# A change to a kernel

A Trainium2 kernel in raw Bass. Each change is traced through the code before it is run; then its result is given, and at the end why.

## The inputs

From the reference program:

~~~python
D_MODEL = 1024
BATCH = 1
SEQ = 256
DEPTH = 2
D_MIX = D_MODEL
SSD_INNER = D_MIX // 2
SSD_HEAD_DIM = 64
SSD_HEADS = SSD_INNER // SSD_HEAD_DIM
SSD_GROUPS = 2
SSD_STATE = 128
SSD_CONV = 4
SSD_CHUNK = 128
SSD_XBC = SSD_INNER + 2 * SSD_GROUPS * SSD_STATE
POOL_WIDTH = D_MIX // 4
POOL_GROUPS = 4
POOL_GROUP_DIM = POOL_WIDTH // POOL_GROUPS
ATTN_WIDTH = D_MIX - SSD_INNER - POOL_WIDTH
ATTN_HEAD_DIM = 64
ATTN_HEADS = ATTN_WIDTH // ATTN_HEAD_DIM
ROPE_DIM = ATTN_HEAD_DIM // 4
ROPE_THETA = 500000.0
MOBA_BLOCK = 256
MOBA_TOPK = 3
MOBA_QCHUNK = 64
D_FF = 2816
RMS_EPS = 1e-6
OFF_Z = 0
OFF_XBC = OFF_Z + SSD_INNER
OFF_DT = OFF_XBC + SSD_XBC
OFF_POOL = OFF_DT + SSD_HEADS
OFF_Q = OFF_POOL + POOL_WIDTH
OFF_K = OFF_Q + ATTN_WIDTH
OFF_V = OFF_K + ATTN_WIDTH
IN_COLS = OFF_V + ATTN_WIDTH
GRID_W = 64
CTX_LEN = 256
HEAD_DIM = 64
N_HEADS_A = 8
N_KV_A = 2
N_HEADS_B = 8
N_KV_B = 2
G_A = N_HEADS_A // N_KV_A
G_B = N_HEADS_B // N_KV_B
QA = N_HEADS_A * HEAD_DIM
def setup_inputs(seed=0):
    out = dict(first_inputs(seed))
    for name, value in second_inputs(seed + 1).items():
        if name != "x":
            out[name + "_2"] = value
    return out
def setup_inputs(seed=0):
    import zlib
    import numpy as np
    out = dict(_drawn_inputs(seed))
    spreads = {}
    factors = {'conv_b': 4.274,
     'ctx_2': 6.201,
     'ada_b_2': 4.182,
     'norm1_g_2': 3.318,
     'norm2_g_2': 3.616,
     'qnorm_a_2': 8.0,
     'knorm_a_2': 8.0,
     'qnorm_b_2': 8.0,
     'knorm_b_2': 8.0,
     'sink_b_2': 8.0}
    for name, (base, spread) in spreads.items():
        noise = np.random.default_rng([zlib.crc32(name.encode()), seed]).standard_normal(out[name].shape)
        drawn = base * np.exp(spread * noise) if base else spread * noise
        out[name] = jnp.asarray(drawn.astype(out[name].dtype))
    for name, factor in factors.items():
        out[name] = (out[name] * factor).astype(out[name].dtype)
    return out
~~~

## The kernel

This version passes the check below. Parts that the changes do not touch are left out, as marked.

~~~python
from contextlib import ExitStack, contextmanager
import numpy as np
import concourse.bass as bass
from concourse import mybir
F32 = mybir.dt.float32
F32R = mybir.dt.float32r
ACT = mybir.ActivationFunctionType
ALU = mybir.AluOpType
AX = mybir.AxisListType.X
P = 128
S = 256
NT = S // P
D = 1024
KD = D // P
DEPTH = 2
# ... lines 16 to 18 left out
FC = 256
FB = FC // P
N1 = F1 // FC
NX = FE // FC
NM = NE * NX
GC = 512
PIECE = 2048
# ... lines 26 to 28 left out
OFF_XBC, OFF_DT, OFF_U, OFF_Q, OFF_K, OFF_V = 512, 1536, 1544, 1800, 2056, 2312
# ... lines 30 to 42 left out
PER_TURN = {'act_ff1': {'a_done': 2,
             'a_free': 2,
# ... lines 45 to 50 left out
 'act_ff2': {'a_done': 2,
             'a_free': 2,
# ... lines 53 to 58 left out
 'act_ffn': {'a_done': 2,
             'a_free': 2,
# ... lines 61 to 66 left out
 'dve_ff1': {'ada_bias0': 16,
# ... lines 68 to 72 left out
             'hi': 6,
# ... lines 74 to 76 left out
 'dve_ff2': {'ada_bias0': 16,
# ... lines 78 to 82 left out
             'hi': 6,
# ... lines 84 to 86 left out
 'dve_ffn': {'hi': 6, 'ht_hi': 2, 'sg0': 2, 'sg1': 2},
# ... lines 88 to 109 left out
    def loop(self, engine, label, turns, start=0):
        before = dict(self.count)
# ... lines 112 to 115 left out
        per = {k: v - before.get(k, 0) for k, v in self.count.items() if v != before.get(k, 0)}
# ... lines 117 to 121 left out
    of = {"W": iter([(r, j) for r in range(NWIDE) for j in range(NX)]), "M": iter([(MID, j) for j in range(NX)]),
          "N": iter([(r, j) for r in range(TALL, LAST) for j in range(NX)]), "L": iter([(LAST, j) for j in range(NX)])}
    order = [next(of[kind]) for kind in kinds]
# ... lines 125 to 147 left out
def build(nc, T, out, mods, kept):
    ctx = ExitStack()
    with ctx:
# ... lines 151 to 158 left out
        sem = Sems()
        raw = sb("raw", [P, 3, PIECE])
        a_hi, a_lo = sb("a_hi", [P, 2, 2, PIECE], F32R), sb("a_lo", [P, 2, 2, PIECE], F32R)
# ... lines 162 to 169 left out
        sg = sb("sg", [P, NT, FC])
        hb = sb("hb", [P, NT, FC])
# ... lines 172 to 188 left out
        def over(name, at, shape, dt=F32):
# ... lines 190 to 232 left out
        crow = [raw[0:1, 2, c * GC:(c + 1) * GC] for c in range(2)]
# ... lines 234 to 289 left out
        before, count_to = rpart(0, P), rpart(P, P)
# ... lines 291 to 295 left out
        above, of_rank, times_id = rpart(432, NE, NE), rpart(496, NE, NE), rpart(560, NE, NE)
        by_expert, by_rank = rpart(624, 4, NE), rpart(656, 4, NE)
        sorted_by = rpart(688, 4, NE, NE)
        slot_gate = rpart(944, 8)
        twice = rpart(952, NT, 2, P // 2)
        onehot = [arena[:, ARENA - i * SLOTS - SLOTS:ARENA - i * SLOTS] for i in range(2)]
        assert e_at // 4 + 2 * SLOTS <= ARENA
        yc_hi, yc_lo = xg_hi[:, :, 0:P], xg_lo[:, :, 0:P]
        a2_hi, a2_lo, b2 = x_lo[:, :, 0:P], x_lo[:, :, P:2 * P], x_hi[:, :, 0:P]
        y2_hi, y2_lo = (x[:].rearrange("p k s -> p (k s)").rearrange("p (i n) -> p i n", n=D) for x in (x_hi, x_lo))
        onehot2 = [h[:].rearrange("p b s -> p (b s)")[:, 0:S] for h in (ht_hi, ht_lo)]
        BH = P // 2
        down_hi, down_lo = (d_hi, e_hi), (d_lo, e_lo)
        raws = [raw[:, 0, :], raw[:, 1, :], raw[:, 2, :], xn[:].rearrange("p t n -> p (t n)")]
        def tall(r):
            i = r - TALL
            return CAPS[i], slice(OFFS[i], OFFS[i] + CAPS[i])
        def summed(r):
            return P if r == LAST else CAPS[r - TALL]
        def banks_of(c):
            return 4 + c % 2, 5 - c % 2
        CONV_UNITS = [1024, 2048, 0, 1536, 2560, 512]
        def pair_of(p):
            return p // 8, p // 4 % 2, p % 4
        PAIRS = 16
        def heads_of(p):
            y, t, g = pair_of(p)
            return slice(t * 16 + y * 8 + 2 * g, t * 16 + y * 8 + 2 * g + 2)
        def values_of(u):
            return u // 4, u // 2 % 2, u % 2, (4 if u >= 14 else 6) + u % 2
        def out_of(n, half=None):
            y, t = n // 2, n % 2
            g0, ng = (0, 4) if half is None else (2 * half, 2)
            return slice(4 * y + g0, 4 * y + g0 + ng), slice(t * P, (t + 1) * P), slice(g0 * P, (g0 + ng) * P)
        XT = ((6, 7, 0, 1), (2, 3, 6, 7))
        def turned_x(t, k):
            return psum[:, XT[t][k // 2], (k % 2) * P:(k % 2) * P + P]
        block = ctx.enter_context(nc.Block())
        def colsof(row):
            return row.rearrange("(k p) -> p k", p=P)
        def kview(w):
            return w.rearrange("(k p) n -> p k n", p=P)
        IN_UNITS = [(OFF_DT, 8), (1024, 512), (512, 512), (OFF_U, 512), (OFF_K, 512), (0, 512)]
        @block.sync
        def _(sp):
            seen = Seen()
            def piece(j, src, dst, free=None):
                free = free or f"split{j}"
                sp.wait_ge(sem[free], seen(free))
                sp.sem_inc(sem["past_wait"], 1)
                sp.dma_start(dst, src).then_inc(sem[f"raw{j}"], 16)
            def plain(w, c0, n):
                v = kview(w)
                for j in range(2):
                    dst = raw[:, j, 0:4 * n].rearrange("p (k n) -> p k n", n=n)
                    piece(j, v[:, 4 * j:4 * j + 4, bass.ds(c0, n)], dst)
            def gate_up(wg, wu, c0, free=None):
                for j, w in enumerate((wg, wu)):
                    piece(j, kview(w)[:, :, bass.ds(c0, FC)],
                          raw[:, j, :].rearrange("p (k n) -> p k n", n=FC), free and f"{free}{j}")
            def down(wd, c0):
                piece(2, wd[bass.ds(c0, FC), :].rearrange("(b p) n -> p b n", p=P),
                      raw[:, 2, :].rearrange("p (b n) -> p b n", n=D))
            def ffn(label, wg, wu, wd, after, ada=None, loaded=False, halved=False, free=None):
                if halved:
                    for j in range(2):
                        sp.wait_ge(sem[f"split{j}"], seen(f"split{j}"))
                        for i, w in enumerate((wg, wu)):
                            sp.dma_start(raw[:, j, i * D:(i + 1) * D].rearrange("p (k n) -> p k n", n=FC),
# ... lines 365 to 370 stand in the diff
                            seen(f"split{j}")
                    gate_up(wg, wu, FC)
                if ada is None:
                    with seen.loop(sp, label, N1 - 2) as i:
                        gate_up(wg, wu, i * FC + 2 * FC)
# ... lines 376 to 381 stand in the diff
                    sp.sem_inc(sem["past_wait"], 1)
                    with seen.loop(sp, label, 4) as i:
                        for q in range(2):
                            sp.wait_ge(sem[f"ada_acc{q}"], seen(f"ada_acc{q}"))
# ... lines 386 to 396 stand in the diff
                after[1]()
            def layer(l):
                W = {k: T[k][l] for k in ("ff1_w_gate", "ff1_w_up", "ff1_w_down", "w_in", "w_out",
                                          "ff2_w_gate", "ff2_w_up", "ff2_w_down")}
                ffn("sp_ff1", W["ff1_w_gate"], W["ff1_w_up"], W["ff1_w_down"],
                    [lambda: plain(W["w_in"], *IN_UNITS[0]), lambda: plain(W["w_in"], *IN_UNITS[1])],
                    ada=(T["ada_w_2"][l], 0, 1), loaded=l > 0, halved=l == 0)
                for u in IN_UNITS[2:]:
                    plain(W["w_in"], *u)
                plain(W["w_out"], 0, GC)
                for c in range(2):
                    for j in range(2):
                        piece(j, kview(T["ada_w_2"][0])[:, 4 * j:4 * j + 4, bass.ds(l * D + c * GC, GC)],
                              raw[:, j, :].rearrange("p (k n) -> p k n", n=GC), f"ctx_used{j}" if c else None)
                seen("xt_psum", 4 * NT if l == 0 else 8 * NT + 7)
                sp.wait_ge(sem["xt_psum"], seen("xt_psum"))
                sp.sem_inc(sem["past_wait"], 1)
                for j in range(2):
                    sp.dma_start(wo_raw[:, j, :].rearrange("p (k n) -> p k n", n=GC),
                                 kview(W["w_out"])[:, 4 * j:4 * j + 4, GC:2 * GC]).then_inc(sem["last_in"], 16)
                if l + 1 < DEPTH:
                    first = [lambda: gate_up(T["ff1_w_gate"][l + 1], T["ff1_w_up"][l + 1], 0),
                             lambda: gate_up(T["ff1_w_gate"][l + 1], T["ff1_w_up"][l + 1], FC)]
                else:
                    first = [lambda: plain(T["attn_w_in_2"][0], 0, GC), lambda: plain(T["attn_w_in_2"][0], GC, GC)]
                ffn("sp_ff2", W["ff2_w_gate"], W["ff2_w_up"], W["ff2_w_down"], first, ada=(T["ada_w_2"][l], 1, 2), free="ctx_used")
            sp.dma_start(res[:], T["x"][0].rearrange("(t p) n -> p t n", p=P)).then_inc(sem["x_in"], 16)
            for l in range(DEPTH):
                layer(l)
            wi = T["attn_w_in_2"][0]
            plain(wi, 2 * GC, GC)
            plain(wi, 512, 256)
            plain(wi, 1280, 256)
            for c in range(2):
                plain(T["attn_w_out_2"][0], c * GC, GC)
            ffn("sp_ffn", T["ffn_w_gate_2"][0], T["ffn_w_up_2"][0], T["ffn_w_down_2"][0],
                [lambda: plain(T["conv_w_in_2"][0], CONV_UNITS[0], GC),
                 lambda: plain(T["conv_w_in_2"][0], CONV_UNITS[1], GC)])
            for c0 in CONV_UNITS[2:]:
                plain(T["conv_w_in_2"][0], c0, GC)
            for c in range(2):
                plain(T["conv_w_out_2"][0], c * GC, GC)
            plain(T["router_w_2"][0], 0, NE)
            mg, mu = T["moe_w_gate_2"][0], T["moe_w_up_2"][0]
            md = T["moe_w_down_2"][0]
            sp.wait_ge(sem["m_rows"], 1)
            for i, x in enumerate((x_hi, x_lo)):
                sp.dma_start(kept[i], f(x[:])).then_inc(sem["x_kept"], 16)
            sp.wait_ge(sem["m_ids"], 1)
            expert = {}
            for n, (what, c) in enumerate(PIECES):
                r, j = ORDER[c]
                if r not in expert:
                    expert[r] = sp.value_load(ids_int[0:1, r:r + 1], min_val=0, max_val=NE - 1)
                if n == FIRST:
                    sp.wait_ge(sem["m_xg"], KD + KD // 2)
                if BEFORE[n] is not None:
                    sp.wait_ge(sem["m_split"], BEFORE[n] + 1)
                to, arrived = raws[HOME[n]], sem[f"m_raw{HOME[n]}"]
                if n < 2:
                    for i, w in enumerate((mg, mu)):
                        sp.dma_start(to[:, i * D:(i + 1) * D].rearrange("p (k n) -> p k n", n=FC),
                                     kview(w[expert[r]])[:, 4 * n:4 * n + 4, 0:FC]).then_inc(arrived, 16)
                    continue
                if what < 2:
                    w = kview((mg, mu)[what][expert[r]])[:, :, j * FC:(j + 1) * FC]
                    sp.dma_start(to.rearrange("p (k n) -> p k n", n=FC), w).then_inc(arrived, 16)
                else:
                    w = md[expert[r]][j * FC:(j + 1) * FC, :].rearrange("(b p) n -> p b n", p=P)
                    sp.dma_start(to.rearrange("p (b n) -> p b n", n=D), w).then_inc(arrived, 16)
            for t in range(NT):
                for h in range(2):
                    cols = slice(h * 512, h * 512 + 512)
                    sp.wait_ge(sem["final"], 2 * t + h + 1)
                    sp.dma_start(out[0, t * P:(t + 1) * P, cols], res[:, t, cols]).then_inc(sem["stored"], 16)
            sp.wait_ge(sem["stored"], 64)
        @block.gpsimd
        def _(pool):
# ... lines 475 to 527 left out
            def pool_branch(l):
                W = T["pool_w"][l]
                pool.wait_ge(sem["uq_out"], seen("uq_out"))
                pool.sem_inc(sem["past_wait"], 1)
                n = PAD + S
                a, b = uw
                src, dst = a, b
                link(nc.gpsimd.tensor_copy(um[:], a[:, :, PAD:n]))
                for g in range(4):
                    w = 1 << g
                    lo = 2 * w - 1
                    link(nc.gpsimd.tensor_tensor(dst[:, :, lo:n], src[:, :, lo:n], src[:, :, lo - w:n - w], ALU.add))
                    rows = slice(64 * (g % 2), 64 * (g % 2) + 64)
                    c = g // 2
                    link(nc.gpsimd.tensor_tensor(pm[rows, c, :], dst[rows, c, PAD:n],
                                                 rcnt[rows, c, :], ALU.mult))
                    src, dst = dst, src
                nc.gpsimd.tensor_tensor(um[:], pm[:], um[:], ALU.subtract).then_inc(sem["pooled"], 1)
            def mixer_loads(l):
                for dst, src in [(convw, T["conv_w"][l].rearrange("j (c p) -> p j c", p=P)),
                                 (convb, T["conv_b"][l].rearrange("(c p) -> p c", p=P)),
                                 (dskip, bc(T["d_skip"][l])), (dtb, T["dt_bias"][l].unsqueeze(1)),
                                 (alog, T["a_log"][l].unsqueeze(1))] + [
                                 (poolw[64 * (g % 2):64 * (g % 2) + 64, g // 2, 64 * (g % 2):64 * (g % 2) + 64],
                                  T["pool_w"][l, g]) for g in range(4)]:
                    pool.dma_start(dst, src, allow_slow_non_contiguous=True).then_inc(sem["mix_par"], 16)
            for l in range(DEPTH):
                if l == 0:
                    gains_in()
                else:
                    columns([(0, colsof(T["ff1_norm_pre"][l]))])
                row(T["ff1_norm_post"][l])
                mixer_loads(l)
                modulation(l, "pool_ada1", 0)
                columns([(0, colsof(T["mix_norm_pre"][l]))])
                row(T["mix_norm_post"][l])
                for c in range(2):
                    pool.dma_start(crow[c], T["ada_b_2"][0][bass.ds(l * D + c * GC, GC)].unsqueeze(0)).then_inc(sem["ctx_bias"], 16)
                pool_branch(l)
                gains_in()
                pool.dma_start(gcol[:, 0, 0:4], colsof(T["ssd_norm"][l]), allow_slow_non_contiguous=True).then_inc(sem["gain"], 16)
                pool.dma_start(gcol[:, 0, 4:6], colsof(T["pool_scale"][l]), allow_slow_non_contiguous=True).then_inc(sem["gain"], 16)
                nc.gpsimd.memset(gcol[:, 0, 6:8], 1.0).then_inc(sem["gain_one"], 1)
                for c in range(2):
                    if c:
                        columns([(0, colsof(T["ff2_norm_pre"][l]))])
                    pool.wait_ge(sem["ctx_row"], seen("ctx_row", 2))
                    pool.sem_inc(sem["past_wait"], 1)
                    pool.dma_start(M[0, 0, bass.ds(l * D + c * GC, GC)].unsqueeze(0), crow[c]).then_inc(sem["ctx_stored"], 16)
                row(T["ff2_norm_post"][l])
                modulation(l, "pool_ada2", 1)
                pool.wait_ge(sem["ctx_stored"], seen("ctx_stored", 32))
            def part(l, r, i):
                return M[l, r, i * D:(i + 1) * D]
            G1, G2 = T["norm1_g_2"], T["norm2_g_2"]
            columns([(0, colsof(G1[0])), (1, colsof(part(0, 1, 0))), (2, colsof(part(0, 1, 1)))])
            row(part(0, 1, 2))
            load(ctxr, T["ctx_2"][0].rearrange("(t p) n -> p t n", p=P), "ctx_in")
            for dst, src in [(before, T["c_before"]), (count_to, T["c_count"]), (band[:], T["c_band"]),
                             (rope2, T["c_rope2"]), (nsink, bc(T["sink_b_2"][0])),
                             (convw2, T["conv_w_2"][0].rearrange("j (c p) -> p j c", p=P))] + [
                             (qkg[:, i, :], bc(T[n][0])) for i, n in enumerate(
                                 ("qnorm_a_2", "qnorm_b_2", "knorm_a_2", "knorm_b_2"))]:
                load(dst, src, "att_in")
            columns([(0, colsof(G1[0])), (1, colsof(part(0, 0, 0))), (2, colsof(part(0, 0, 1)))])
            pool.wait_ge(sem["att_in"], 16 * 10)
            for y in range(2):
                pool.wait_ge(sem["q_out"], y + 1)
                for t in range(NT):
# ... lines 597 to 602 stand in the diff
                row(part(l, 1, i + 2))
                if (l, i) == (1, 0):
                    seen("x_lo", KD)
            pool.wait_ge(sem["x_kept"], 32)
            pool.wait_ge(sem["m_spread_done"], 1)
            for i, x in enumerate((x_hi, x_lo)):
                pool.dma_start(f(x[:]), kept[i]).then_inc(sem["x_back"], 16)
            pool.wait_ge(sem["x_back"], 32)
        @block.tensor
        def _(pe):
            seen = Seen()
            seen.count.update({"raw0": 16, "raw1": 16, "split0": 1, "split1": 1, "split2": 1, "x_lo": 8, "ada_acc0": 1, "ada_acc1": 1})
            pe.sem_inc(sem["a_done"], 2)
            pe.sem_inc(sem["d_done"], 1)
            par = [0]
            def mm3(o, xh, xl, wh, wl, start, last):
                pe.matmul(o, xh, wh, start=start, stop=False, skip_group_check=True)
                pe.matmul(o, xh, wl, start=False, stop=False, skip_group_check=True)
                return pe.matmul(o, xl, wh, start=False, stop=last, skip_group_check=True)
            def keep_busy(bank, n):
                for _ in range(n):
                    pe.matmul(bank[:, 0:P], ident[:], ident[:], start=True, stop=True)
            def split_in():
                for j in range(2):
                    pe.wait_ge(sem[f"split{j}"], seen(f"split{j}"))
            def wview(n):
                b = par[0]
                return [w[:, b, :, 0:4 * n].rearrange("p j (k n) -> p j k n", n=n) for w in (a_hi, a_lo)]
            fresh = [0]
            def x_in(k):
                if fresh[0] and (fresh[0] == 1 or k % 2 == 0):
                    pe.wait_ge(sem["x_lo"], seen("x_lo", fresh[0]))
                if k == KD - 1:
                    fresh[0] = 0
            def turn_rows(t):
                for k in range(KD):
                    if k % (KD // 2) == 0:
                        pe.wait_ge(sem["res_ready"], seen("res_ready"))
                    ins = pe.transpose(turned_x(t, k), res[:, t, k * P:(k + 1) * P], ident[:])
                    if k % 2:
                        ins.then_inc(sem["xt_psum"], 1)
            def gate_up_by_tiles():
                split_in()
                b = par[0]
                for t in range(NT):
                    arrived = ("x_lo0", "x_lo")[t]
                    for k in range(KD):
                        pe.wait_ge(sem[arrived], seen(arrived))
                        wh, wl = (w[:, b, :, k * FC:(k + 1) * FC] for w in (a_hi, a_lo))
                        ins = mm3(psum[:, 4 + t, :].rearrange("p (a n) -> p a n", n=FC),
                                  x_hi[:, k, t * P:(t + 1) * P], x_lo[:, k, t * P:(t + 1) * P],
                                  wh, wl, k == 0, k == KD - 1)
                        if t == 0 and k == 5:
                            turn_rows(1)
                    ins.then_inc(sem["a_done"] if t else sem["gu0"], 1)
                par[0] ^= 1
            HELD = [[v.rearrange("p (k n) -> p k n", n=GC) for v in w] for w in ([h[:] for h in wo_hi], [wo_lo[:, j, :] for j in range(2)])]
            def plain_tok(outs, n, c0=0, w=None, last=True, rows=False, between=None, held=None):
                w = w or n
                wh, wl = held or [[v[:, j] for j in range(2)] for v in wview(n)]
                for t in range(NT):
                    for k in range(KD):
                        x_in(k)
                        if between and t and k == 5:
                            between(0)
                        ins = mm3(outs[t], x_hi[:, k, t * P:(t + 1) * P], x_lo[:, k, t * P:(t + 1) * P],
                                  wh[k // 4][:, k % 4, c0:c0 + w], wl[k // 4][:, k % 4, c0:c0 + w],
                                  k == 0, k == KD - 1)
                    if rows and t == 0:
                        ins.then_inc(sem["y0"], 1)
                if last:
                    ins.then_inc(sem["a_done"], 1)
                    par[0] ^= 0 if held else 1
            def plain_tr(outs, n, last=True):
# ... lines 677 to 685 left out
                if last:
                    ins.then_inc(sem["a_done"], 1)
# ... lines 688 to 690 left out
            def gate_up():
                split_in()
                b = par[0]
                for t in range(NT):
                    for k in range(KD):
                        x_in(k)
                        wh, wl = (w[:, b, :, k * FC:(k + 1) * FC] for w in (a_hi, a_lo))
                        ins = mm3(psum[:, 4 + t, :].rearrange("p (a n) -> p a n", n=FC),
                                  x_hi[:, k, t * P:(t + 1) * P], x_lo[:, k, t * P:(t + 1) * P],
                                  wh, wl, k == 0, k == KD - 1)
                    ins.then_inc(sem["a_done"] if t else sem["gu0"], 1)
# ... lines 702 to 712 left out
            def down(first):
                pe.wait_ge(sem["split2"], seen("split2"))
                pe.wait_ge(sem["ht"], seen("ht"))
                for t in range(NT):
                    ins = down_tile(t, d_hi, d_lo, ht_hi, ht_lo, first, False)
                ins.then_inc(sem["d_done"], 1)
# ... lines 719 to 739 left out
            def first_gate_up():
                for half in range(2):
                    pe.wait_ge(sem[f"split{half}"], seen(f"split{half}"))
                    for t in range(NT):
                        for k in range(4 * half, 4 * half + 4):
                            if t == 0:
                                x_in(k)
                            wh, wl = (w[:, 0, :, k * FC:(k + 1) * FC] for w in (a_hi, a_lo))
                            ins = mm3(psum[:, 4 + t, :].rearrange("p (a n) -> p a n", n=FC),
                                      x_hi[:, k, t * P:(t + 1) * P], x_lo[:, k, t * P:(t + 1) * P],
                                      wh, wl, k == 0, k == KD - 1)
                        if half:
                            ins.then_inc(sem["a_done"] if t else sem["gu0"], 1)
# ... lines 753 to 765 left out
            def ffn(label, n, ada=False, halved=False, by_tiles=False, next_by_tiles=False):
# ... lines 767 to 773 left out
                gate_up(); down(True)
# ... lines 775 to 777 left out
                with seen.loop(pe, label, (n - 3) // 2 - ada):
                    for q in range(2):
                        gate_up(); down(False)
# ... lines 781 to 783 left out
                if ada:
                    gate_up(); down(False); column_sum(1); turn_hidden()
                    gate_up(); down(False); turn_hidden()
                for _ in range((n - 3) % 2):
                    gate_up(); down(False); turn_hidden()
# ... lines 789 to 840 left out
            def moe_gate_up(c):
# ... lines 842 to 849 left out
                for t in range(2 if r < TALL else 1):
                    if t and c:
                        pe.wait_ge(sem["m_ht"], c)
                    for k in range(KD):
# ... lines 854 to 857 left out
                        wh, wl = (w[:, c % 2, :, k * FC:(k + 1) * FC] for w in (a_hi, a_lo))
                        o = psum[0:rows, banks_of(c)[t], :].rearrange("p (a n) -> p a n", n=FC)
# ... lines 860 to 971 left out
            def mixer():
# ... lines 973 to 986 left out
                def z_tile(t):
# ... lines 988 to 991 left out
                    if t:
                        ins.then_inc(sem["a_done"], 1)
                        par[0] ^= 1
                def context(c, bank):
                    if c == 0:
                        for j in range(2):
                            seen(f"raw{j}", 16 * (N1 + len(IN_UNITS) + 1))
                    for j in range(2):
                        pe.wait_ge(sem[f"raw{j}"], seen(f"raw{j}", 16))
                        for k in range(4):
                            ins = pe.matmul(bank[32 * k:32 * k + 32, :], cs[:, 4 * j + k, 0:1].broadcast_to([P, 32]),
                                            raw[:, j, k * GC:(k + 1) * GC], start=j == 0, stop=j == 1)
                        ins.then_inc(sem[f"ctx_used{j}"], 1)
                    if c:
                        for j in range(2):
                            seen(f"raw{j}", 16 * N1)
# ... lines 1008 to 1097 left out
            for l in range(DEPTH):
# ... lines 1099 to 1101 left out
                ffn("pe_ff1", N1, True, l == 0, l > 0)
                seen("res_ready", 2 * NT)
                to_x(16); mixer()
                ffn("pe_ff2", N1, True, by_tiles=True, next_by_tiles=l + 1 < DEPTH)
# ... lines 1106 to 1154 left out
            event("q_split2"); event("q_split2"); event("q_split2")
# ... lines 1156 to 1175 left out
            to_x(20); ffn("pe_ffn", N1)
# ... lines 1177 to 1192 left out
        def _(act):
            seen = Seen()
            seen.count.update({"a_done": 2, "y_done": 1, "raw0": 16, "raw1": 16})
# ... lines 1196 to 1203 left out
            def unit():
                act.wait_ge(sem["a_done"], seen("a_done"))
            def unit_skip():
                seen("a_done")
            def split_piece(j, n=PIECE, early=0):
                if j == 0:
                    act.wait_ge(sem["a_done"], seen("a_free") - early)
                act.wait_ge(sem[f"raw{j}"], seen(f"raw{j}", 16))
                go(a_hi[:, par[0], j, 0:n], raw[:, j, 0:n], ACT.Copy).then_inc(sem["hi"], 1)
                par[0] ^= j
            def split_a(n=PIECE):
                split_piece(0, n)
                split_piece(1, n)
            def split_half(j):
                if j == 0:
                    seen("a_free")
                act.wait_ge(sem[f"raw{j}"], seen(f"raw{j}", 16))
                go(a_hi[:, 0, :, j * D:(j + 1) * D], raw[:, j, :].rearrange("p (i n) -> p i n", n=D), ACT.Copy).then_inc(sem["hi"], 1)
                par[0] ^= j
            def split_d():
                act.wait_ge(sem["d_done"], seen("d_free"))
                act.wait_ge(sem["raw2"], seen("raw2", 16))
                go(d_hi[:], raw[:, 2, :], ACT.Copy).then_inc(sem["hi"], 1)
# ... lines 1227 to 1229 left out
            def silu(t, scaled):
                go(sg[:, t, :], psum[:, 4 + t, 0:FC], ACT.Silu, scale=xscale[:, t:t + 1] if scaled else 1.0).then_inc(sem[f"sg{t}"], 1)
            def period(u, ahead, last=False, scaled=False):
# ... lines 1233 to 1240 left out
                if last:
                    seen("d_free")
                    act.wait_ge(sem["last_in"], seen("last_in", 16))
                    go(w2_hi[:], xn[:].rearrange("p t n -> p (t n)"), ACT.Copy).then_inc(sem["hi"], 1)
                unit()
                silu(1, scaled)
            def ffn(label, n, nxt, split=False, scaled=False, by_tiles=False):
# ... lines 1248 to 1255 left out
                for t in range(NT):
# ... lines 1257 to 1259 left out
                    if t == 0 and not by_tiles:
                        split_piece(0)
# ... lines 1262 to 1281 left out
            def passage(wait, mean_of=None, piece=False):
                for t in range(NT):
# ... lines 1284 to 1288 left out
                    if t == 0:
                        if piece:
                            split_piece(1)
# ... lines 1292 to 1334 left out
            def passage_by_tiles(mean_of, wait, of_mixer):
# ... lines 1336 to 1345 left out
                split_piece(0, early=1 if of_mixer else 0)
# ... lines 1347 to 1355 left out
                split_piece(1)
# ... lines 1357 to 1365 left out
            def mixer():
# ... lines 1367 to 1396 left out
                for j in range(2):
                    seen(f"raw{j}", 32)
# ... lines 1399 to 1431 left out
                seen("a_free")
                act.wait_ge(sem["last_in"], seen("last_in", 32))
                for j in range(2):
                    go(wo_hi[j][:], wo_raw[:, j, :], ACT.Copy).then_inc(sem["hi"], 1)
            act.wait_ge(sem["pool_zero"], 8)
            table(ACT.Sqrt)
            for l in range(DEPTH):
# ... lines 1439 to 1446 left out
                ffn("act_ff1", N1, 4 * 8, l > 0, l > 0)
                passage(ffn_done(N1), D / 4, True)
                to_x(False); mixer()
                split_piece(0, early=1)
                split_piece(1)
                passage_by_tiles(D, unit, True)
                ffn("act_ff2", N1, PIECE, True, True, l + 1 < DEPTH)
                if l + 1 < DEPTH:
                    passage_by_tiles(D / 4, lambda: act.wait_ge(sem["d_done"], seen("y_done", N1)), False)
            passage(ffn_done(N1), D / 4, True)
            q5 = qq.rearrange("p t (y g v d) -> p t y v g d", y=2, v=2, d=64)
            def heads(ap):
                return ap.rearrange("p (g d) -> p g d", d=64)
            to_x()
            act.wait_ge(sem["ctx_in"], 16)
            pre_norm(lambda t: ctxr[:, t, :], lambda t: None)
            unit()
            for t in range(NT):
                for v in range(2):
                    ins = go(q5[:, t, 0, v], heads(psum[:, 4 + t, v * 256:(v + 1) * 256]), ACT.Copy)
            ins.then_inc(sem["heads_out"], 1)
            act.wait_ge(sem["heads_out"], 1)
            qsq3 = qsq.rearrange("p (t n) -> p t n", t=NT)
            go(qsq3[:, :, 0:512], qq[:, :, 0:512], ACT.Square).then_inc(sem["q_out"], 1)
            split_a()
            unit()
            go(kk[:, 2:4, 0:P], psum[:, 6:8, 0:P], ACT.Copy)
            go(vk[:, 2:4, 0:P], psum[:, 6:8, P:2 * P], ACT.Copy)
            for t in range(NT):
                ins = go(q5[:, t, 1, 0], heads(psum[:, 6 + t, 256:512]), ACT.Copy)
            ins.then_inc(sem["heads_out"], 1)
            split_a(4 * 256)
            unit()
            to_x()
            split_a(4 * 256)
            for t in range(NT):
                go(q5[:, t, 1, 1], heads(psum[:, 4 + t, 0:256]), ACT.Copy)
            go(vk[:, 2:4, P:2 * P], psum[:, 4:6, 384:512], ACT.Copy)
            link(go(kk[:, 2:4, P:2 * P], psum[:, 4:6, 256:384], ACT.Copy))
            go(qsq3[:, :, 512:1024], qq[:, :, 512:1024], ACT.Square).then_inc(sem["q_out"], 1)
            go(ksq[:, 512:1024], kk[:, 2:4, :].rearrange("p t n -> p (t n)"), ACT.Square).then_inc(sem["squares"], 1)
            event("sum_ready")
            go(rms, rms, ACT.Sqrt, scale=1.0 / 64, bias=epsc[:, 0:1]).then_inc(sem["head_root"], 1)
            for y, b in ((0, 6), (1, 0)):
                unit()
                ins = go(kk[:, 0:2, y * P:(y + 1) * P], psum[:, b:b + 2, 0:P], ACT.Copy)
                go(vk[:, 0:2, y * P:(y + 1) * P], psum[:, b:b + 2, P:2 * P], ACT.Copy).then_inc(sem["heads_out"], 1)
            link(ins)
            go(ksq[:, 0:512], kk[:, 0:2, :].rearrange("p t n -> p (t n)"), ACT.Square).then_inc(sem["squares"], 1)
            event("sum_ready")
            go(ctx_rms, ctx_rms, ACT.Sqrt, scale=1.0 / 64, bias=epsc[:, 0:1]).then_inc(sem["head_root"], 1)
            table(ACT.Exp)
            event("qk2_psum")
            blocks = psum[:, 0:4, :].rearrange("p b (h s) -> p (b h) s", s=S)
            go(x_hi[:, 0:4, :], blocks[:, 0:4], ACT.Copy).then_inc(sem["qk_hi2"], 1)
            go(x_hi[:, 4:8, :], blocks[:, 4:8], ACT.Copy).then_inc(sem["qk_hi2"], 1)
            event("qk2_psum")
            go(k_hi, psum[:, 4:6, :], ACT.Copy).then_inc(sem["qk_hi2"], 1)
            def exps(p):
                act.wait_ge(sem["amax"], 4 * DEPTH + p + 1)
                h = heads_of(p)
                for v in range(2):
                    n = 2 * p + v
                    go(prob2[p % 2][:, v, :], psum[:, 2 * (p % 2) + v, :], ACT.Exp, scale=rms[:, h][:, v:v + 1], bias=sm2[:, 1, n:n + 1],
                       accum_out=sm2[:, 2, n:n + 1]).then_inc(sem["probs2"], 1)
                if pair_of(p)[0]:
                    go(sm2[:, 0, 2 * p:2 * p + 2], sm2[:, 0, 2 * p:2 * p + 2], ACT.Exp).then_inc(sem["sink_exp"], 1)
            def turned_probs(p):
                y, t, g = pair_of(p)
                n = p // 4
                for v in range(2):
                    act.wait_ge(sem["pT2_psum"], 2 * p + v + 1)
                    if n > 1 and g == 0:
                        act.wait_ge(sem["pv2_psum"], 2 * (n - 2) + 2)
                    go(pT2[n % 2][v][:, :, g * P:(g + 1) * P], psum[:, 4 + v, :].rearrange("p (j q) -> p j q", q=P), ACT.Copy
                       ).then_inc(sem["pT2"], 1)
            def values_out(n, half=None):
                k, q, at = out_of(n, half)
                act.wait_ge(sem["pv2_psum"], 2 * n + (1 if half == 0 else 2))
                go(out_t[64:P, k, q], psum[64:P, 5 if half else 7, at].rearrange("p (g q) -> p g q", q=P), ACT.Copy).then_inc(sem["out_v1"], 1)
            def out_hi(k, done):
# ... lines 1528 to 1539 stand in the diff
                if p in (11, 13):
                    out_hi(p - 11, 2)
            table(ACT.Sqrt)
            for half in range(2):
                values_out(3, half)
                out_hi(4 + 2 * half, 4 + half)
            unit()
            split_a()
            unit()
            passage(None); to_x(); table(ACT.Silu); ffn("act_ffn", N1, PIECE)
            passage(None, None, True); to_x()
            for half in range(2):
                if half:
                    split_a()
                unit()
                go(cg, psum[:, 4 + 2 * half:6 + 2 * half, :].rearrange("p b (h s) -> p (b h) s", s=S), ACT.Copy).then_inc(sem["cg"], 1)
                split_a(); unit()
                split_a(); unit()
                if half == 0:
                    event("cg_used")
            event("mixed_conv")
            for k in range(KD):
                go(x_hi[:, k, :], mod[:, k, :], ACT.Copy).then_inc(sem["x_hi"], 1)
            split_a()
            unit()
            split_a(4 * NE)
            unit()
            passage(None); to_x()
            unit()
            event("top2")
            go(lg[:, 6, :, 0:1], lg[:, 6, :, 0:1], ACT.Exp).then_inc(sem["top2_exp"], 1)
            table(ACT.Silu)
            def hi(n):
                what, c = PIECES[n]
                act.wait_ge(sem[f"m_raw{HOME[n]}"], RAW_AT[n])
                if what < 2:
                    if c > 1:
                        act.wait_ge(sem["m_half"], HALVES[c - 1])
                    to = a_hi[:, c % 2, what, :]
                else:
                    if c > 1:
                        act.wait_ge(sem["m_down"], c - 1)
                    if c == 1:
                        act.wait_ge(sem["m_xg_lo"], KD + KD // 2)
                    to = down_hi[c % 2][:]
                of = raws[HOME[n]]
                if n < 2:
                    to, of = a_hi[:, 0, :, n * D:(n + 1) * D], of.rearrange("p (i n) -> p i n", n=D)
                go(to, of, ACT.Copy).then_inc(sem["m_hi"], 1)
            def gathered2(pair):
                act.wait_ge(sem["m_xg"], pair + 1)
                for k in (2 * pair, 2 * pair + 1):
                    of = psum[:, k // 2, (k % 2) * S:(k % 2) * S + P + BH]
                    go(a2_hi[:, k, :], of[:, 0:P], ACT.Identity, bias=gcol[:, 1, k:k + 1], scale=gcol[:, 3, k:k + 1])
                    ins = go(b2[:, k, 0:BH], of[:, P:P + BH], ACT.Identity, bias=gcol[:, 1, k:k + 1], scale=gcol[:, 3, k:k + 1])
                ins.then_inc(sem["m_xg_hi"], 1)
            def gathered(k):
                act.wait_ge(sem["m_xg"], KD // 2 + k + 1)
                bank = k % 3
                go(xg_hi[:, k, :], psum[:, bank, 0:PLAIN], ACT.Identity, bias=gcol[:, 1, k:k + 1],
                   scale=gcol[:, 3, k:k + 1])
                go(x_both[:, k, 0:P // 2], psum[:, bank, PLAIN:SLOTS], ACT.Identity, bias=gcol[:, 1, k:k + 1],
                   scale=gcol[:, 3, k:k + 1]).then_inc(sem["m_xg_hi"], 1)
            act.wait_ge(sem["x_kept"], 32)
            gathered2(0)
            gathered2(1)
            hi(0)
            gathered2(2)
            hi(1)
# ... lines 1609 to 1621 left out
            def moe_silu(c, t):
# ... lines 1623 to 1632 left out
                go(sg[0:rows, t, :], psum[0:rows, banks_of(c)[t], 0:FC], ACT.Silu).then_inc(sem["m_sg"], 1)
# ... lines 1634 to 1656 left out
            for c in range(NM):
# ... lines 1658 to 1662 left out
                if c + 1 < NM:
                    hi(n)
                if two:
                    moe_silu(c, 0)
                if c + 1 < NM:
                    hi(n + 1)
# ... lines 1669 to 1672 left out
                hi(n)
# ... lines 1674 to 1676 left out
        def _(dve):
            seen = Seen()
            seen.count.update({"a_done": 2, "y_done": 1})
# ... lines 1680 to 1695 left out
            def unit():
                dve.wait_ge(sem["a_done"], seen("a_done"))
            def unit_skip(n=1):
                seen("a_done", n)
            def split_piece(j, n=PIECE):
                event("hi")
                V.tensor_tensor(a_lo[:, par[0], j, 0:n], raw[:, j, 0:n], f(a_hi[:, par[0], j, 0:n]),
                                ALU.subtract).then_inc(sem[f"split{j}"], 1)
                par[0] ^= j
            def split_a(n=PIECE):
                split_piece(0, n)
                split_piece(1, n)
            def split_half(j):
                event("hi")
                h, o = (w[:, 0, :, j * D:(j + 1) * D] for w in (a_hi, a_lo))
                V.tensor_tensor(o, raw[:, j, :].rearrange("p (i n) -> p i n", n=D), f(h), ALU.subtract).then_inc(sem[f"split{j}"], 1)
                par[0] ^= j
            def split_d():
                event("hi")
                V.tensor_tensor(d_lo[:], raw[:, 2, :], f(d_hi[:]), ALU.subtract).then_inc(sem["split2"], 1)
# ... lines 1716 to 1719 left out
            def hidden(t, scale):
                event(f"sg{t}")
                up = psum[:, 4 + t, FC:2 * FC]
# ... lines 1723 to 1726 left out
            def period(u, ahead, scale=None, ada=None, last=False):
# ... lines 1728 to 1734 left out
                if last:
                    event("hi")
# ... lines 1737 to 1753 left out
            def ffn(label, n, nxt, scale=None, ada=False, split=False, by_tiles=False):
# ... lines 1755 to 1762 left out
                for t in range(NT):
# ... lines 1764 to 1767 left out
                    if t == 0 and not by_tiles:
                        split_piece(0)
# ... lines 1770 to 1816 left out
            def passage(wait, eps=None, piece=False, n_gain=1):
                event("gain_row", 16)
                column_scale(n_gain)
                for t in range(NT):
# ... lines 1821 to 1840 left out
                    if t == 0 and piece:
                        split_piece(1)
# ... lines 1843 to 1863 left out
            def passage_by_tiles(eps, wait, of_mixer):
# ... lines 1865 to 1879 left out
                split_piece(0)
# ... lines 1881 to 1893 left out
                split_piece(1)
# ... lines 1895 to 1898 left out
            def mixer():
# ... lines 1900 to 2018 left out
                for j in range(2):
                    event("hi")
# ... lines 2021 to 2027 left out
            for l in range(DEPTH):
# ... lines 2029 to 2036 left out
                ffn("dve_ff1", N1, 4 * 8, by_row if l else None, ada=True, split=l > 0)
                passage(ffn_done(N1), 4 * EPS, True)
# ... lines 2039 to 2041 left out
                ffn("dve_ff2", N1, PIECE, by_row, ada=True, split=True, by_tiles=l + 1 < DEPTH)
                if l + 1 < DEPTH:
                    passage_by_tiles(4 * EPS, lambda: dve.wait_ge(sem["d_done"], seen("y_done", N1)), False)
            passage(ffn_done(N1), 4 * EPS, True, 3)
# ... lines 2046 to 2103 left out
            for y in range(2):
                event("qk_hi2")
                V.tensor_tensor(x_lo[:, 4 * y:4 * y + 4, :], blocks[:, 4 * y:4 * y + 4], f(x_hi[:, 4 * y:4 * y + 4, :]),
                                ALU.subtract).then_inc(sem["q_split2"], 1)
            event("qk_hi2")
            V.tensor_tensor(k_lo, psum[:, 4:6, :], f(k_hi), ALU.subtract).then_inc(sem["q_split2"], 1)
            def maxima(p):
                y, t, g = pair_of(p)
                c = slice(2 * p, 2 * p + 2)
                dve.wait_ge(sem["scores"], 4 * DEPTH + p + 1)
# ... lines 2114 to 2140 left out
            for p in range(PAIRS):
# ... lines 2142 to 2144 left out
                if p in (2, 4, 7, 9):
                    split_piece(int(p in (4, 9)))
# ... lines 2147 to 2156 left out
            to_x(3); ffn("dve_ffn", N1, PIECE)
            passage(ffn_done(N1), None, True, 3)
# ... lines 2159 to 2230 left out
            def piece_lo(n):
                what, c = PIECES[n]
                dve.wait_ge(sem["m_hi"], n + 1)
                h, o = (a_hi[:, c % 2, what, :], a_lo[:, c % 2, what, :]) if what < 2 else (down_hi[c % 2][:], down_lo[c % 2][:])
                of = raws[HOME[n]]
                if n < 2:
                    h, o = (w[:, 0, :, n * D:(n + 1) * D] for w in (a_hi, a_lo))
# ... lines 2238 to 2300 left out
            def moe_hidden(c, t):
# ... lines 2302 to 2318 left out
                V.scalar_tensor_tensor(hb[0:rows, t, :], sg[0:rows, t, :], g, psum[0:rows, banks_of(c)[t], FC:2 * FC],
# ... lines 2320 to 2404 left out
def kernel(**inputs):
# ... lines 2406 to 2418 left out
    mods = nc.dram_tensor("mods", (DEPTH, 2, ADA), F32).ap()
# ... lines 2420 to 2423 left out
~~~

## The check

Each version is built for the chip and then run in the instruction-level simulator with its race detector on. The run must end, and the outputs must be finite and agree with the reference within bounds. A version can fail by a data race, a semaphore race, a deadlock, NaN or inf, wrong values, a read of memory that it has not written, or a refusal by the build. The simulator fills memory that was never written with NaN and refuses most reads of bytes that still belong to an earlier tile. The race detector takes semaphore waits and drains, with what follows from them, as order. Queue order serves between TensorE's matmuls and transposes, except in the row-tile case below; on another engine it does not order a compute instruction's write after an earlier compute instruction's read, whatever the distance. It also counts as data races, when nothing orders them, two engines on one PSUM bank and 32-partition quadrant, reads included; two matmuls from different row tiles of one tiling mode into one bank and quadrant; and two Pool instructions in which different Q7 cores both read or both write the same 16 partitions, the cores being counted from each operand's start partition. A wait on an engine's compute instruction covers its earlier compute instructions. Most reads of SBUF or PSUM bytes last written under another tensor's name are refused, padding included.

## Change 1, to the kernel above

~~~diff
--- before.py
+++ after.py
@@ -365,6 +365,8 @@
                                          kview(w)[:, 4 * j:4 * j + 4, 0:FC]).then_inc(sem[f"raw{j}"], 16)
                     gate_up(wg, wu, FC)
                 elif not loaded:
+                    if free:
+                        sp.wait_ge(sem["last_in"], seen("last_in", 32))
                     gate_up(wg, wu, 0, free)
                     if free:
                         for j in range(2):
@@ -376,6 +378,7 @@
                         down(wd, i * FC)
                 else:
                     gate_up(wg, wu, 2 * FC)
+                    down(wd, 0)
                     if ada[1]:
                         sp.wait_ge(sem["ctx_stored"], seen("ctx_stored", 32))
                     sp.wait_ge(sem["res_ready"], seen("res_ready", ada[2] * 2 * NT))
@@ -386,11 +389,11 @@
                             sp.sem_inc(sem["past_wait"], 1)
                             sp.dma_start(adaw[:, q], kview(ada[0])[:, :, bass.ds(i * 2 * AC + (ada[1] * 8 + q) * AC, AC)]
                                          ).then_inc(sem[f"ada_in{q}"], 16)
-                            down(wd, i * 2 * FC + q * FC)
                             gate_up(wg, wu, i * 2 * FC + (3 + q) * FC)
-                    down(wd, (N1 - 3) * FC)
+                            down(wd, i * 2 * FC + (1 + q) * FC)
                 sp.dma_start(xn[:].rearrange("p t n -> p (t n)").rearrange("p (b n) -> p b n", n=D),
                              wd[(N1 - 1) * FC:N1 * FC, :].rearrange("(b p) n -> p b n", p=P)).then_inc(sem["last_in"], 16)
+                seen("last_in", 16)
                 after[0]()
                 down(wd, (N1 - 2) * FC)
                 seen("split2")
@@ -597,6 +600,13 @@
                     q = qq[:, t, y * 512:(y + 1) * 512].rearrange("p (h d) -> p h d", d=64)
                     ins = nc.gpsimd.tensor_tensor(q, q, qkg[:, y:y + 1, :].broadcast_to([P, 8, 64]), ALU.mult)
                 ins.then_inc(sem["q_gained"], 1)
+            UNITS = DEPTH * (2 * N1 + len(IN_UNITS) + 2) + 5
+            pool.wait_ge(sem["q_split2"], 3)
+            for n in range(2):
+                pool.wait_ge(sem["a_done"], UNITS + n + 1)
+                for j in range(2):
+                    pool.wait_ge(sem[f"raw{j}"], 16 * (UNITS + DEPTH + 2 + n))
+                    nc.gpsimd.tensor_copy(a_hi[:, 1 - n, j, :], raw[:, j, :]).then_inc(sem["hi"], 1)
             gains_in()
             for l, i, g in ((0, 3, G2), (1, 0, G1), (1, 3, G2)):
                 columns([(0, colsof(g[l])), (1, colsof(part(l, 1, i))), (2, colsof(part(l, 1, i + 1)))])
@@ -1528,12 +1538,13 @@
                 act.wait_ge(sem["out_v1"], done)
                 act.wait_ge(sem["out_v0"], done)
                 go(x_hi[:, k:k + 2, :], out_t[:, k:k + 2, :], ACT.Copy).then_inc(sem["x_hi"], 2)
+            for j in range(2):
+                seen(f"raw{j}", 32)
+            seen("a_free"); seen("a_free")
             exps(0)
             for p in range(PAIRS):
                 if p + 1 < PAIRS:
                     exps(p + 1)
-                if p in (1, 3, 6, 8):
-                    split_piece(int(p in (3, 8)))
                 turned_probs(p)
                 if p > 4 and p % 4 == 1:
                     values_out(p // 4 - 1)
~~~

### Trace

1. Hunks in order.
 - sp `ffn`: a wait `last_in` with `seen("last_in", 32)` before `gate_up(wg, wu, 0, free)` (ff2 only).
 - sp: `down(wd, 0)` moves above the `ctx_stored` and `res_ready` waits; touches `raw[:, 2, :]`, `split2`, `raw2`.
 - sp loop: `gate_up` now precedes `down`, whose index becomes `i*2 + 1 + q`; the trailing `down(N1 - 3)` goes; `seen("last_in", 16)` is added.
 - Pool: four copies `raw[:, j] -> a_hi[:, 1 - n, j]`, incrementing `hi`, waiting on `q_split2`, `a_done`, `raw0/1`.
 - Act: four `split_piece` calls are replaced by count adjustments for `raw0`, `raw1` and `a_free`.

2. Is the sp `last_in` count right? Layer 0: ff1's `xn` DMA gives 16 and `seen("last_in", 16)` follows; the two `wo_raw` DMAs give 32, and the wait is for 48. ff2's `xn` gives 64. Layer 1: 80, then 112 with the two `wo_raw` DMAs. Every producer is a DMA issued earlier by sp, so the wait can be met.

3. Are all down pieces still loaded once? With `N1 - 3 = 8` from `seen.loop(sp, label, 4)` of two, `N1 = 11`. New order: down 0; then in the loop gu3, down1, gu4, down2, up to gu10, down8. Then `xn` takes down 10 and `down(wd, (N1 - 2) * FC)` takes 9. The set is 0 to 10. Per loop turn the counts remain two of `split0`, `split1`, `split2` and one of each `ada_acc`. gu3 waits only for the split of gu2, and down1 for the split of down0, so each piece follows its predecessor in its own buffer. No cycle shows in the printed lines.

4. Pool counts. a_done starts at 2 (`pe.sem_inc(sem["a_done"], 2)`). Per layer, 2·11 gate/up units, 6 input units and 2 for `w_out` make 30; two layers make 60, plus 5 attention units gives 65 = `UNITS`. The first attention `w_out` unit has ordinal 65 from zero and needs unit 63 finished, which is a_done 66 = `UNITS + 1`. The second needs 67. These match.

5. Raw counts. Per layer raw0 receives 11 + 6 + 1 + 2 (context) + 11 = 31 pieces. The halved start adds one, since both `w` DMAs for j go to `raw{j}`. Through the fifth attention unit: 62 + 1 + 5 = 68. The next is 69 = 65 + 2 + 2, and then 70. Both match `16 * (UNITS + DEPTH + 2 + n)`.

6. Buffer parity. The second `w_out` half uses `wo_hi` and `par[0] ^= 0 if held else 1`, so the a buffers turn 29 times a layer: 58 + 5 = 63, and the next buffer is 1. Pool uses `1 - n` = 1, then 0. Act omits two units, an even number of flips, so its `par` stays right; it advances `a_free` by 2 and each raw by 32.

7. Could the `hi` increments from Pool and Act mix? Before: Pool waits for `q_split2` 3, which DVE increments after all its earlier `event("hi")` waits, so earlier increments are consumed. After: Act's next `split_a()` follows all its `exps(p)`, and `exps(15)` waits for an `amax` from DVE. DVE reaches that after its p = 9 split, so the four Pool increments have been consumed. The semaphore question closes there.

8. Pool data hazards. PE's reads of the previous occupant finish before a_done 66 or 67; Act's writes and DVE's reads of it precede the split that PE waited on. A new raw DMA waits on `split{j}`, which follows DVE's `hi` wait and so Pool's read. The operands are SBUF only, which Pool may use. The `F32R` destination is a converting copy as on Act; the Trainium skill does not say how Pool rounds it, so the step rests on no known fault. No deadlock either: piece 70 needs only DVE's p = 2 and p = 4 splits, which need Pool copies already done. Pool's later `gains_in()` serves work after attention.

9. What does the early `down(wd, 0)` overwrite? `down` goes to `raw[:, 2, :]`. The kernel also has `crow = [raw[0:1, 2, c * GC:(c + 1) * GC] for c in range(2)]`, which is partition 0, columns 0 to 1023 of the same buffer. Pool loads `ada_b_2` there, waits for `ctx_row`, and issues `pool.dma_start(M[0, 0, ...], crow[c]).then_inc(sem["ctx_stored"], 16)`. These two DMAs read `raw[0, 2, 0:1024]` until `ctx_stored` has grown by 32.
 Before the change, ff2's first down came after `sp.wait_ge(sem["ctx_stored"], seen("ctx_stored", 32))`. Now it is issued first.

10. Does another wait order the two? sp's waits before that write, in ff2 of layer 0:
 - `last_in` 48, for `wo_raw`, issued by sp itself;
 - `ctx_used0/1`, from PE after the context matmuls, before any store of their result;
 - `split0/1` of units 0 and 1 of ff2, from DVE;
 - `split2`, whose last increment came from ff1's final down piece.
 The split waits may cover DVE's own access to `crow`, because DVE is earlier in program order. They do not cover Pool's store, a DMA issued after `ctx_row`.
 Could DVE depend on Pool after the store? The gain columns for ff2 come from `columns([(0, colsof(T["ff2_norm_pre"][l]))])`, issued for c = 1 before the `ctx_row` wait and the second store. `row(T["ff2_norm_post"][l])` and `modulation(l, "pool_ada2", 1)` come later, and no printed line makes sp's write wait for their DMAs. The Trainium skill's DMA page says DMAs are not ordered by queue and that only the full completion increment tells of completion; the two DMAs are also from different engines. The printed waits for `ctx_stored` are sp's, now too late, and Pool's at the end of the layer. DVE's mixer body is partly left out; no printed line supplies an order.

11. The same occurs in layer 1's ff2. In ff1 (`ada[1]` = 0) the early down is harmless: layer 0 has no context row yet, and in layer 1 Pool and sp had both waited for the earlier stores. The `res_ready` wait still precedes the `adaw` DMAs.

12. Weighing: the Pool transfer is counted correctly. The moved down piece writes `raw[0, 2, 0:1024]` with no wait between it and the context-row store that reads those bytes. The detector goes by order, so it should report this in layer 0's ff2, before the attention code is reached. If timing alone decided, wrong values in `mods` would be possible, but the race comes first. Expected: a data race.

Verdict before the run: it fails with a data race (chance of passing: 14 in 100).

### Result

The version failed with a data race.

~~~text
RaceCondition: Single-core race (core 0)
WRITE(raw) without proper synchronization with prior op READ(raw) that updates ctx_stored to 32, but this WRITE only waited on ctx_stored >= 16. Both are SDMA packets (numbered per (queue, engine) ring, over the whole run, in the order their producers registered them): prior is packets on SWDGE queue 0 (qPoolDynamic) engines 0,1,2,3,4,5,6,7,8,9,10,11,12,13,14,15 (#42 on engine 0); current is packets on HWDGE queue of SP (qSPDynamicHW) engines 0,1,2,3,4,5,6,7,8,9,10,11,12,13,14,15 (#70 on engine 0): different DMA queues, and nothing but a waited semaphore orders packets across queues. Remedy: w [cut]
Prior Instruction I-2493 :  PL DMACopy out=[dt.float32@mods_set+512:[[32, 16], [1, 1], [1, 32]]] in=[dt.float32@raw_set+4608:[[6144, 1], [32, 16], [1, 32]]] queue=qPoolDynamic mode=Copy oob_is_err=True cce_op=AluOpType.bypass single_packet=False ant_dge_precooked=False  update:S[ctx_stored]+=16
Current Instruction I-247 :  SP DMACopy out=[dt.float32@raw_set+4096:[[6144, 128], [1024, 2], [1, 1024]]] in=[dt.float32@in_ff2_w_down_set:[[1024, 128], [131072, 2], [1, 1024]]] queue=qSPDynamicHW mode=Copy oob_is_err=True cce_op=AluOpType.bypass single_packet=False ant_dge_precooked=True  update:S[raw2]+=16
~~~

## Trying a fix

Steps 9 and 10 found this fault. The prior read, I-2493 at `raw_set+4608`, is the store of `crow[1]`, raising `ctx_stored` to 32; I-247 is the hoisted `down(wd, 0)`, writing from `raw_set+4096` with only 16 covered. The down must follow the wait, yet can still precede `res_ready`.

~~~diff
--- before.py
+++ after.py
@@ -379,7 +379,7 @@
                 else:
                     gate_up(wg, wu, 2 * FC)
-                    down(wd, 0)
                     if ada[1]:
                         sp.wait_ge(sem["ctx_stored"], seen("ctx_stored", 32))
+                    down(wd, 0)
                     sp.wait_ge(sem["res_ready"], seen("res_ready", ada[2] * 2 * NT))
                     sp.sem_inc(sem["past_wait"], 1)
~~~

With the wait first, `ctx_stored` has reached 32 in layer 0 and 64 in layer 1 before either write to `raw[:, 2, :]`, so both context stores have been read out. No count changes, and the waits of sp keep their order. The main risk is a second fault behind the first: the Pool copies into the `F32R` buffer `a_hi`, whose rounding and counts were never reached, or the new order of pieces in the loop. The counts recounted in the trace hold, so a pass is likelier than not. Chance of passing: 70 in 100.

The patched version passed the check.

The pass confirms that the `ctx_stored` wait closes the race, with the Pool copies and the reordered loop accepted as they stand, though no run tested those hunks alone and the patched version was not run on a chip. The patch cures the fault. The waits of sp do not all keep their order, as the text before the run says: in ff2 the `split2` wait inside `down(wd, 0)` now stands below the `ctx_stored` wait. The patch gives up, in ff2, only the overlap of `down(wd, 0)` with the context stores; the load still goes ahead of the `res_ready` wait. The same branch serves both layers, so the printed code shows no other place to mend.

## Why change 1 failed

Nothing but a waited semaphore orders DMAs on different queues; the message states this rule, and the Trainium skill's DMA page agrees that the full completion increment is the ordering an author has. Before the change, ff2's first `down` stood in the loop, below the `ctx_stored` wait of sp. On a chip, weights could replace the second half of that row before it reaches `mods`; how likely the overlap is was not run.

The trace in hindsight. Steps 9 and 10 decided it, though one sentence of step 10 does not hold. Step 10 says of the split waits that "They do not cover Pool's store". By the message the write lacked order after the second store only: it was already ordered after the first, and the printed lines do not show through which wait. Step 7 leans on `amax` increments in left-out DVE lines, and step 8 leaves Pool's rounding open. The patched version keeps the Pool copies and the Act counts, so the check found nothing against them; that settles nothing about a chip.

To carry over. When a DMA load is moved ahead of a semaphore wait, list every other name that views the destination bytes, such as `crow` inside `raw`, and check that the waits left above the load, with what follows from them, order it after every earlier read or write of those bytes, a DMA's at its full count.
